# A change to a kernel

A Trainium2 kernel in Tile. Each change is traced through the code before it is run; then its result is given, and at the end why.

## The inputs

From the reference program:

~~~python
D_MODEL = 1024
BATCH = 1
SEQ = 256
DEPTH = 2
EPS = 1e-6
POOL_WINDOWS = (2, 4, 8, 16)
N_POOL_GROUPS = len(POOL_WINDOWS)
POOL_GROUP_DIM = D_MODEL // N_POOL_GROUPS
HEAD_DIM = 64
HEADS_PER_GROUP = D_MODEL // HEAD_DIM
DILATED_PATTERNS = ((128, 1), (512, 4), (2048, 16))
N_ATT_GROUPS = len(DILATED_PATTERNS)
N_HEADS_TOTAL = N_ATT_GROUPS * HEADS_PER_GROUP
Q_WIDTH = N_HEADS_TOTAL * HEAD_DIM
KV_WIDTH = 2 * Q_WIDTH
MERGED_WIDTH = HEADS_PER_GROUP * HEAD_DIM
QBLK = 128
NEG_INF = -1e30
N_BUCKETS = 32
MAX_EXACT = N_BUCKETS // 2
MAX_DISTANCE = 2048
D_FF_DENSE = ((8 * D_MODEL // 3 + 255) // 256) * 256
N_EXPERTS = 8
TOP_K = 2
D_FF_EXPERT = 7 * D_MODEL // 2
MOE_BLOCK = 256
N_A_LAYERS = DEPTH // 2
N_B_LAYERS = DEPTH - N_A_LAYERS
N_DENSE = (DEPTH + 1) // 2
N_MOE = DEPTH // 2
kernel_name = "yoco_pool_dilated_moe_hybrid"
_drawn_inputs = setup_inputs
def setup_inputs(seed: int = 0) -> dict:
    key = jax.random.key(seed)
    ks = jax.random.split(key, 20)
    def nrm(k, shape, fan_in):
        return jax.random.normal(k, shape, jnp.float32) * (fan_in ** -0.5)
    def gain(k, shape):
        return 1.0 + 0.05 * jax.random.normal(k, shape, jnp.float32)
    return {
        "x": jax.random.normal(ks[0], (BATCH, SEQ, D_MODEL), jnp.float32),
        "a_norm": gain(ks[1], (N_A_LAYERS, D_MODEL)),
        "a_proj": nrm(ks[2], (N_A_LAYERS, N_POOL_GROUPS, POOL_GROUP_DIM, POOL_GROUP_DIM), POOL_GROUP_DIM),
        "a_scale": gain(ks[3], (N_A_LAYERS, D_MODEL)),
        "kv_norm": gain(ks[4], (D_MODEL,)),
        "w_kv": nrm(ks[5], (D_MODEL, KV_WIDTH), D_MODEL),
        "b_norm": gain(ks[6], (N_B_LAYERS, D_MODEL)),
        "w_q": nrm(ks[7], (N_B_LAYERS, D_MODEL, Q_WIDTH), D_MODEL),
        "w_o": nrm(ks[8], (N_B_LAYERS, MERGED_WIDTH, D_MODEL), MERGED_WIDTH),
        "rel_bias": 0.5 * jax.random.normal(ks[9], (N_BUCKETS, N_HEADS_TOTAL), jnp.float32),
        "ffn_norm": gain(ks[10], (DEPTH, D_MODEL)),
        "dense_w_gate": nrm(ks[11], (N_DENSE, D_MODEL, D_FF_DENSE), D_MODEL),
        "dense_w_up": nrm(ks[12], (N_DENSE, D_MODEL, D_FF_DENSE), D_MODEL),
        "dense_w_down": nrm(ks[13], (N_DENSE, D_FF_DENSE, D_MODEL), D_FF_DENSE),
        "moe_router": nrm(ks[14], (N_MOE, D_MODEL, N_EXPERTS), D_MODEL),
        "moe_w_gate": nrm(ks[15], (N_MOE, N_EXPERTS, D_MODEL, D_FF_EXPERT), D_MODEL),
        "moe_w_up": nrm(ks[16], (N_MOE, N_EXPERTS, D_MODEL, D_FF_EXPERT), D_MODEL),
        "moe_w_down": nrm(ks[17], (N_MOE, N_EXPERTS, D_FF_EXPERT, D_MODEL), D_FF_EXPERT),
        "final_norm": gain(ks[18], (D_MODEL,)),
    }
def setup_inputs(seed=0):
    import zlib
    import numpy as np
    out = dict(_drawn_inputs(seed))
    spreads = {}
    factors = {'b_norm': 3.869}
    for name, (base, spread) in spreads.items():
        noise = np.random.default_rng([zlib.crc32(name.encode()), seed]).standard_normal(out[name].shape)
        drawn = base * np.exp(spread * noise) if base else spread * noise
        out[name] = __import__('jax').numpy.asarray(drawn.astype(out[name].dtype))
    for name, factor in factors.items():
        out[name] = (out[name] * factor).astype(out[name].dtype)
    return out
~~~

## The kernel

This version passes the check below. Parts that the changes do not touch are left out, as marked.

~~~python
import math
from contextlib import ExitStack
import numpy as np
import concourse.bacc as _bacc
import concourse.bass as bass
import concourse.tile as tile
from concourse import mybir
from concourse._compat import with_exitstack
from concourse.bass_utils import run_bass_kernel_spmd
F32 = mybir.dt.float32
F32R = mybir.dt.float32r
I32 = mybir.dt.int32
U32 = mybir.dt.uint32
AF = mybir.ActivationFunctionType
ALU = mybir.AluOpType
AX = mybir.AxisListType
# ... lines 17 to 22 stand in the diff
T = 256
D = 1024
NK = D // P
FF = 2816
NE = 8
FE = 3584
EPS = 1e-6
# ... lines 30 to 32 left out
NBUCKETS = 32
MAX_EXACT = 16
MAX_DISTANCE = 2048
A_NORM, A_SCALE, KV_NORM, B_NORM, FFN0, FFN1 = 0, 8, 16, 24, 32, 40
SEGS = 5
PHASES = 7
def shape_constants():
# ... lines 40 to 46 stand in the diff
        inside = (t[:, None] <= t[None, :]) & (t[:, None] > t[None, :] - w)
        cnt = np.minimum(t + 1, w).astype(np.float32)
        band[g] = inside.astype(np.float32) / cnt[None, :] - np.eye(T, dtype=np.float32)
    bands = np.concatenate([band[:, :P, :], band[:, P:, P:]], axis=2)
    bands = np.ascontiguousarray(bands.transpose(1, 0, 2))
    delta = (4 * (np.arange(P)[None, :] - 63) + np.arange(PHASES)[:, None] - 3).reshape(-1)
    n = np.maximum(delta, 0)
    nf = np.maximum(n, 1).astype(np.float32)
    large = MAX_EXACT + (np.log(nf / np.float32(MAX_EXACT)) / np.float32(math.log(MAX_DISTANCE / MAX_EXACT))
                         * np.float32(NBUCKETS - MAX_EXACT)).astype(np.int32)
    bucket = np.where(n < MAX_EXACT, n, np.minimum(large, NBUCKETS - 1))
    onehot = (np.arange(NBUCKETS)[:, None] == bucket[None, :]).astype(np.float32)
    mask = np.zeros((48, PHASES * P), np.float32)
    for g, (w, d) in enumerate(PATTERNS):
        ok = (delta >= 0) & (delta % d == 0) & (n // d <= w // d)
        mask[16 * g:16 * g + 16] = np.where(ok, 0.0, NEG)[None, :]
    return misc, bands, onehot, mask
@with_exitstack
def trunk(ctx, tc, x, a_norm, a_proj, a_scale, kv_norm, w_kv, b_norm, w_q, w_o, rel_bias,
          ffn_norm, w_gate, w_up, w_down, moe_router, moe_gate, moe_up, moe_down, final_norm,
# ... lines 67 to 71 left out
    moe_router, moe_gate, moe_up, moe_down = moe_router[0], moe_gate[0], moe_up[0], moe_down[0]
    cst = ctx.enter_context(tc.tile_pool(name="cst", bufs=1))
    small = ctx.enter_context(tc.tile_pool(name="small", bufs=2))
    rawp = ctx.enter_context(tc.tile_pool(name="rawp", bufs=RING))
    whp = ctx.enter_context(tc.tile_pool(name="whp", bufs=4))
    wlp = ctx.enter_context(tc.tile_pool(name="wlp", bufs=4))
    resid = ctx.enter_context(tc.tile_pool(name="resid", bufs=1))
    psA = ctx.enter_context(tc.tile_pool(name="psA", bufs=4, space=PSUM))
    psB = ctx.enter_context(tc.tile_pool(name="psB", bufs=4, space=PSUM))
    dpool = ctx.enter_context(tc.tile_pool(name="dpool", bufs=1, space=DRAM))
    def phase(name, bufs=1, side=None):
        c = ExitStack()
        return c, c.enter_context(tc.tile_pool(name=name, bufs=bufs, side=side, reuse_waits="tile"))
    def bankA(name):
        return psA.tile([P, 512], F32, tag="a", name=name)
    def bankB(name):
        return psB.tile([P, 512], F32, tag="b", name=name)
# ... lines 89 to 91 left out
    def later(n, fn, rank=1):
        serial[0] += 1
        pending.append((clock[0] + n, rank, serial[0], fn))
    def tick():
        clock[0] += 1
        while True:
            due = [p for p in pending if p[0] <= clock[0]]
            if not due:
                break
            due.sort(key=lambda p: p[:3])
            pending.remove(due[0])
            due[0][3]()
# ... lines 104 to 111 stand in the diff
    part_pools = [(whp, wlp)]
    turn = [0]
    def split(raw, name):
        rows, cols = raw.shape[1], raw.shape[2]
        hp_, lp_ = part_pools[turn[0] % len(part_pools)]
        turn[0] += 1
        h = hp_.tile([P, 1024], F32R, tag="wh", name=f"wh_{name}")[:, :rows * cols]
        l = lp_.tile([P, 1024], F32R, tag="wl", name=f"wl_{name}")[:, :rows * cols]
        hv = h.rearrange("p (k n) -> p k n", k=rows)
        lv = l.rearrange("p (k n) -> p k n", k=rows)
        nc.scalar.activation(hv, raw, AF.Copy)
        nc.vector.tensor_sub(lv, raw, hv.bitcast(F32))
        return hv, lv
    def mm3(o, terms, start, stop, weights_first):
        n = len(terms)
        for k, (wh, wl, xh, xl) in enumerate(terms):
            for m, xx in enumerate((xh, xl)):
                a, b = (wh, xx) if weights_first else (xx, wh)
                nc.tensor.matmul(o, a, b, start=start and k == 0 and m == 0, stop=False)
        for k, (wh, wl, xh, xl) in enumerate(terms):
            a, b = (wl, xh) if weights_first else (xh, wl)
# ... lines 133 to 174 stand in the diff
            def mm(wh, wl, j=j):
                mm3(outs(j), [(wh[:, k, :], wl[:, k, :], xh()[:, k, :], xl()[:, k, :]) for k in range(rows)],
                    start, stop, True)
            step(u, lambda raw, j=j: raw[:, :, j * P:(j + 1) * P], f"{name}_{j}", mm, post if j == 1 else None)
    misc = cst.tile([P, 3 * P], F32, name="misc")
    ident = misc[:, 0:P]
    tri = misc[:, P:2 * P]
    iota = misc[:, 2 * P:3 * P]
    vt = cst.tile([P, 48], F32, name="vt")
    ones = cst.tile([P, P], F32, name="ones")
    nc.vector.memset(ones, 1.0)
    mhalf = cst.tile([P, 2], F32, name="mhalf")
    nc.vector.memset(mhalf, -0.5)
    def rstd_of(ss, name):
        v = small.tile([P, 2], F32, tag="rv", name=f"rv_{name}")
        nc.vector.tensor_scalar(v, ss, 1.0 / D, EPS, op0=ALU.mult, op1=ALU.add)
        r = cst.tile([P, 2], F32, name=f"rstd_{name}")
        nc.gpsimd.tensor_tensor(r, v, mhalf, op=ALU.pow)
        return r
    def sum_squares(sq, name):
        sqs = small.tile([P, T], F32, tag="dg", name=f"sqs_{name}", bufs=1)
        nc.vector.tensor_reduce(sqs, sq.rearrange("p k t -> p t k"), axis=AX.X, op=ALU.add)
        return sqs
    def token_rstd(sqs, name):
        ps = bankB(f"ps_st_{name}")
        for i in range(2):
            nc.tensor.matmul(ps[:, i:i + 1], sqs[:, i * P:(i + 1) * P], ones[:, 0:1], start=True, stop=True)
        r = rstd_of(ps[:, 0:2], name)
        dg = small.tile([P, 2, P], F32, tag="dg", name=f"dg_{name}", bufs=1)
# ... lines 204 to 221 left out
    h2 = resid.tile([P, 2, D], F32, name="h2")
    sq = h2.rearrange("p i (k t) -> p (i k) t", t=T)
    hT_ctx, hp = phase("hp", side="right")
    hT = hp.tile([P, NK, T], F32, name="hT")
    px_ctx, xp = phase("xp")
# ... lines 227 to 233 left out
    for off, src in ((A_NORM, a_norm), (A_SCALE, a_scale), (KV_NORM, kv_norm), (B_NORM, b_norm)):
# ... lines 235 to 241 left out
    ss = small.tile([P, 2], F32, tag="ss", name="ss_x")
# ... lines 243 to 246 left out
    for k in range(NK):
        if k % 2 == 0:
            pt = bankB(f"ps_xT{k}")
# ... lines 250 to 299 left out
    def after_first():
# ... lines 301 to 303 left out
        fp = ff["ctx"].enter_context(tc.tile_pool(name="fp", bufs=1, reuse_waits="tile"))
        ff["t"] = ff["ctx"].enter_context(tc.tile_pool(name="ft", bufs=2, reuse_waits="tile"))
        ff["H"] = fp.tile([P, FF // P, T], F32R, name="hH")
        ff["L"] = fp.tile([P, FF // P, T], F32R, name="hL")
    def ffn_block(b):
        c0 = b * 256
        ps = {}
# ... lines 311 to 330 left out
            nc.vector.tensor_sub(ff["L"][:, 2 * b:2 * b + 2, :], u, hh.bitcast(F32))
# ... lines 332 to 339 left out
    def down_block(b):
        pd = {}
        def out(j):
            if j not in pd:
                pd[j] = bankA(f"ps_d{b}_{j}")
            return pd[j][:, :T]
        def done():
            for j in range(2):
                k = 2 * b + j
                nc.vector.tensor_add(hT[:, k, :], pd[j][:, :T], hT[:, k, :])
                gained_pair(ff["akH"], ff["akL"], hT[:, k, :], k, KV_NORM)
            for k in (2 * b, 2 * b + 1):
                nc.scalar.activation(sq[:, k, :], hT[:, k, :], AF.Square)
            if b == D // 256 - 1:
                st["sq"] = sum_squares(sq, "a")
                later(2, lambda: st.__setitem__("pair", token_rstd(st["sq"], "a")))
                later(3, lambda: st.__setitem__("rb", spread_rstd(st["pair"][1], "a")))
                later(6, residual_tokens)
        r0 = 0
        for rows in (8, 8, 6):
            project(w_down[r0 * P:(r0 + rows) * P, b * 256:(b + 1) * 256], rows,
                    lambda r0=r0, rows=rows: ff["H"][:, r0:r0 + rows, :],
                    lambda r0=r0, rows=rows: ff["L"][:, r0:r0 + rows, :],
                    out, r0 == 0, r0 + rows == FF // P, f"d{b}_{r0}", done if r0 + rows == FF // P else None)
            r0 += rows
    for b in range(D // 256):
        down_block(b)
    at_ctx = ExitStack()
# ... lines 368 to 380 stand in the diff
    def residual_tokens():
        for i in range(2):
            for q in range(2):
                pt = bankB(f"ps_h1{i}_{q}")
# ... lines 385 to 390 stand in the diff
        tb = av["ap"].tile([P, 4, SEGS, P], F32, tag="tb", name=f"tb{b}")
        tv = tb.rearrange("p h s c -> p (h s) c")
        for r in range(2):
            for rk in range(2):
                src = bass.AP(tensor=fd.tensor, offset=fd.offset + (4 * b * SEGS * 3 + r + rk) * P,
                              ap=[[1, 64], [3 * P, 4 * SEGS], [1, 64]])
                nc.scalar.dma_start(tv[r * 64:(r + 1) * 64, :, rk * 64:(rk + 1) * 64], src)
        return tb
    SEG_KEYS = (((0, 1), (0, 0), (1, 0), (2, 0)), ((0, 0), (2, 1), (1, 1), (0, 1)))
    def scores(b, h, i, tb, sm):
        nm = f"{b}_{h}_{i}"
        j, q0 = h // 2, 64 * (h % 2)
        pl = bankB(f"ps_l{nm}")
        for s, (g, kt) in enumerate(SEG_KEYS[i]):
            nc.tensor.matmul(pl[:, s * P:(s + 1) * P], kvT["q", g][q0:q0 + 64, j, i * P:(i + 1) * P],
                             kvT["k", g][q0:q0 + 64, j, kt * P:(kt + 1) * P], start=True, stop=True)
        lg = av["at"].tile([P, 512], F32, tag="lg", name=f"lg{nm}", bufs=4)
        mx = av["at"].tile([P, 2], F32, tag="mx", name=f"mx{nm}", bufs=4)
        sl = slice(0, 4) if i == 0 else slice(4, 0, -1)
        nc.vector.tensor_tensor_reduce(out=lg.rearrange("p (s c) -> p s c", s=4),
                                       in0=pl.rearrange("p (s c) -> p s c", s=4), in1=tb[:, h, sl, ::-1],
                                       op0=ALU.add, op1=ALU.max, scale=1.0, scalar=-3e38, accum_out=mx[:, 0:1])
        nc.vector.tensor_scalar(mx[:, 1:2], mx[:, 0:1], -1.0, None, op0=ALU.mult)
        nc.scalar.activation(lg, lg, AF.Exp, bias=mx[:, 1:2], accum_out=sm[:, i, h:h + 1])
        return lg
    def transpose_probs(b, h, i, lg):
        nm = f"{b}_{h}_{i}"
        pt = bankB(f"ps_pT{nm}")
        for c in range(4):
            nc.tensor.transpose(pt[:, c * P:(c + 1) * P], lg[:, c * P:(c + 1) * P], ident)
        prT = st["late"].tile([P, 512], F32, tag="prT", name=f"prT{nm}")
        nc.scalar.activation(prT, pt, AF.Copy)
        return prT
    def attend(b, h, i, prT, pU):
        o = pU[:, i * T + h * 64:i * T + (h + 1) * 64]
# ... lines 426 to 450 stand in the diff
                oh, ol = o["o"]
                for i in range(2):
                    pw = bankA(f"ps_o{b}_{n}_{i}")
                    mm3(pw, [(wh[:, k, :], wl[:, k, :], oh[:, k, i * P:(i + 1) * P], ol[:, k, i * P:(i + 1) * P])
# ... lines 455 to 460 stand in the diff
        c0 = b * 256
        cur = {"b": b, "probs": {}}
        def begin():
            cur["tb"] = bias_tile(b)
            cur["sm"] = av["at"].tile([P, 2, 4], F32, tag="sm", name=f"sm{b}")
            if prev is not None:
                def bank():
                    prev["U"] = bankB(f"ps_U{prev['b']}")
                later(1, bank)
                for n, (h, i) in enumerate(ITEMS):
                    later(1 + n * 3 // 4, lambda h=h, i=i: attend(prev["b"], h, i, prev["probs"][h, i], prev["U"]))
                later(8, lambda: prev.__setitem__("on", merged(prev["b"], prev["U"], prev["sm"])))
                later(10, lambda: prev.__setitem__("o", turn_merged(prev["b"], prev["on"])))
        then(begin)
        def key_query(g, nm, src, xs_):
            box = {}
            def out(j):
                if not box:
                    box["p"] = bankA(f"ps_{nm}{b}_{g}")
                return box["p"][:, j * T:(j + 1) * T]
            def done():
                if "rb" not in st:
                    later(2, done)
                    return
                rb2 = st["rb"].unsqueeze(1).to_broadcast([P, 2, T])
                dst = av["ap"].tile([P, 2, T], F32, tag=f"{nm}T{g}", name=f"{nm}T{b}_{g}")
                pkv = box["p"].rearrange("p (j t) -> p j t", j=2)
                if nm == "k":
                    nc.vector.tensor_mul(dst, pkv, rb2)
                else:
                    nc.vector.scalar_tensor_tensor(dst, pkv, 0.125, rb2, op0=ALU.mult, op1=ALU.mult)
                kvT[nm, g] = dst
# ... lines 493 to 499 left out
        def start_scores():
            def do_scores(h, i):
                lg = scores(b, h, i, cur["tb"], cur["sm"])
                later(1, lambda: cur["probs"].__setitem__((h, i), transpose_probs(b, h, i, lg)), 0)
            for n, (h, i) in enumerate(ITEMS):
                later(n // 2, lambda h=h, i=i: do_scores(h, i))
        then(start_scores)
        def values(g):
            v0 = 3 * D + g * D + c0
            u = unit(w_kv[:, v0:v0 + 256], NK, 256, f"v{b}_{g}")
            pv = {}
            def done():
                vv = av["ap"].tile([P, 2, T], F32, tag=f"v{g}", name=f"vv{b}_{g}")
                for i in range(2):
                    nc.scalar.activation(vv[:, i, :], pv[i][:, :T], AF.Copy, scale=st["pair"][0][:, i:i + 1])
                kvT["v", g] = vv
            for kh in range(2):
                def mm(wh, wl, kh=kh):
                    for i in range(2):
                        if kh == 0:
                            pv[i] = bankA(f"ps_v{b}_{g}_{i}")
                        ts = slice(i * P, (i + 1) * P)
                        mm3(pv[i][:, :T], [(wh[:, k, :], wl[:, k, :], ff["akH"][:, 4 * kh + k, ts],
                                            ff["akL"][:, 4 * kh + k, ts]) for k in range(4)],
                            kh == 0, kh == 1, False)
                step(u, lambda raw, kh=kh: raw[:, 4 * kh:4 * kh + 4, :], f"v{b}_{g}_{kh}", mm,
                     done if kh == 1 else None)
        for g in range(NG):
            values(g)
        return cur
# ... lines 530 to 633 stand in the diff
            for i in range(2):
                nc.tensor.matmul(px[:, c * P:(c + 1) * P], xm[:, i, k * P:(k + 1) * P], oh[:, i, :],
                                 start=(i == 0), stop=(i == 1))
        pxv = px.rearrange("p (c s) -> p c s", c=4)
# ... lines 638 to 644 stand in the diff
        nc.scalar.activation(ohT.rearrange("p i t -> p (i t)"), po[:, :T], AF.Copy)
    def moe_unit(src, acc, xs_, k0, start, stop, name, post=None):
        u = unit(src, 4, 512, name)
        for kk in range(2):
            def mm(wh, wl, kk=kk):
                xh, xl = xs_()
                c = k0 + 2 * kk
                mm3(acc(), [(wh[:, k, :], wl[:, k, :], xh[:, c + k, :], xl[:, c + k, :]) for k in range(2)],
                    start and kk == 0, stop and kk == 1, False)
            step(u, lambda raw, kk=kk: raw[:, 2 * kk:2 * kk + 2, :], f"{name}_{kk}", mm, post if kk == 1 else None)
# ... lines 655 to 662 stand in the diff
            pt = bankB(f"ps_hT{sfx}{e}_{b}")
            for c in range(4):
                nc.tensor.transpose(pt[:, c * P:(c + 1) * P], hs[:, c * P:(c + 1) * P], ident)
            ptv = pt.rearrange("p (c s) -> p c s", c=4)
            hh = hid["H"][:, 4 * b:4 * b + 4, :]
            nc.scalar.activation(hh, ptv, AF.Copy)
            nc.vector.tensor_sub(hid["L"][:, 4 * b:4 * b + 4, :], ptv, hh.bitcast(F32))
        def scatter(yH, yL, n, i):
            ohT = got()[3]
            pz = bankB(f"ps_z{sfx}{e}_{n}_{i}")
# ... lines 673 to 679 stand in the diff
            def acc(w):
                def f():
                    if w not in ps:
                        ps[w] = bankA(f"ps_m{w}{nm}")
# ... lines 684 to 690 stand in the diff
                later(TURN, lambda: turn_hidden(ps["h"], b))
            for w, src, fn in (("g", moe_gate, gate_done), ("u", moe_up, up_done)):
                for kh in range(2):
                    moe_unit(src[e, kh * 512:(kh + 1) * 512, b * 512:(b + 1) * 512], acc(w),
# ... lines 695 to 700 stand in the diff
        def down_half(n):
            box = {}
            def acc():
                if not box:
                    box["p"] = bankA(f"ps_y{sfx}{e}_{n}")
# ... lines 706 to 713 stand in the diff
                    later(2 + i, lambda i=i: scatter(yH, yL, n, i))
            for q in range(FE // 512):
                moe_unit(moe_down[e, q * 512:(q + 1) * 512, n * 512:(n + 1) * 512], acc,
                         lambda: (hid["H"], hid["L"]), 4 * q, q == 0, q == FE // 512 - 1,
# ... lines 718 to 739 stand in the diff
                g = onehots(e, late, "o")
                for q in range(2):
# ... lines 742 to 757 stand in the diff
        "final_norm"]
_CONSTS = ("misc", "band", "onehot", "mask")
def kernel(**inputs):
    arrays = {f"in_{n}_dram": np.ascontiguousarray(inputs[n]) for n in _INS}
    for n, c in zip(_CONSTS, shape_constants()):
        arrays[f"const_{n}_dram"] = c
# ... lines 764 to 766 left out
    out = nc.dram_tensor("out_0_dram", (1, T, D), F32, kind="ExternalOutput").ap()
# ... lines 768 to 772 left out
~~~

## The check

Each version is built for the chip and then run in the instruction-level simulator with its race detector on. The run must end, and the outputs must be finite and agree with the reference within bounds. A version can fail by a data race, a semaphore race, a deadlock, NaN or inf, wrong values, a read of memory that it has not written, or a refusal by the build. The simulator fills memory that was never written with NaN and refuses most reads of bytes that still belong to an earlier tile. Tile gives a tile its slot at its first write; tiles of one tag take their slots in the order in which the code first writes them, while other ready work may be reordered; a deadlock over slots is found when the kernel is built.

## Change 1, to the kernel above

~~~diff
--- before.py
+++ after.py
@@ -17,6 +17,7 @@
 PSUM = bass.MemoryType.PSUM
 DRAM = bass.MemoryType.DRAM
 RING = 9
+XTRA = 4
 AHEAD = 4
 TURN = 2
 P = 128
@@ -40,7 +41,7 @@
     misc = np.zeros((P, 3 * P), np.float32)
     misc[:, 0:P] = np.eye(P)
     misc[:, P:2 * P] = np.triu(np.ones((P, P)), 1)
-    misc[:, 2 * P:] = np.arange(P)[None, :]
+    misc[:, 2 * P:] = np.arange(1, P + 1)[None, :]
     t = np.arange(T)
     band = np.zeros((len(WINDOWS), T, T), np.float32)
     for g, w in enumerate(WINDOWS):
@@ -104,8 +105,8 @@
     def flush():
         while pending:
             tick()
-    def load(src, rows, cols, name):
-        raw = rawp.tile([P, 2048], F32, tag="raw", name=f"raw_{name}")
+    def load(src, rows, cols, name, pool):
+        raw = pool.tile([P, 2048], F32, tag="raw", name=f"raw_{name}")
         v = raw[:, :rows * cols].rearrange("p (k n) -> p k n", k=rows)
         nc.sync.dma_start(v, src.rearrange("(k p) n -> p k n", p=P))
         return v
@@ -133,42 +134,54 @@
             nc.tensor.matmul(o, a, b, start=False, stop=stop and k == n - 1)
     steps = []
     ahead = [2]
+    flow = {"reach": 0, "parts": {}, "now": 0}
     def step(raw_of, cut, name, mm, post=None):
         steps.append((raw_of, cut, name, mm, post))
     def then(fn):
         steps.append((None, None, None, fn, None))
     def unit(src, rows, cols, name):
         kept = []
-        def get():
+        def get(pool=None):
             if not kept:
-                kept.append(load(src, rows, cols, name))
+                kept.append(load(src, rows, cols, name, pool or rawp))
             return kept[0]
         return get
+    def prefetch(counts):
+        fresh = []
+        for raw_of in [e[0] for e in steps[flow["reach"]:] if e[0] is not None]:
+            if raw_of not in fresh:
+                fresh.append(raw_of)
+        for pool, n in counts:
+            for raw_of in fresh[:n]:
+                raw_of(pool)
+            del fresh[:n]
+    def split_ahead(want):
+        m = flow["now"]
+        while m < len(steps) and want >= 0:
+            raw_of, cut, name = steps[m][:3]
+            if raw_of is not None:
+                if m >= flow["reach"]:
+                    flow["parts"][m] = split(cut(raw_of()), name)
+                    flow["reach"] = m + 1
+                want -= 1
+            m += 1
     def run():
-        parts = {}
-        reach = 0
-        queue = list(steps)
-        steps.clear()
-        for n, (raw_of, cut, name, mm, post) in enumerate(queue):
+        n = 0
+        while n < len(steps):
+            raw_of, cut, name, mm, post = steps[n]
+            flow["now"] = n
             if raw_of is None:
                 mm()
-                continue
-            want = ahead[0]
-            m = n
-            while m < len(queue) and want >= 0:
-                if queue[m][0] is not None:
-                    if m >= reach:
-                        parts[m] = split(cut_of(queue[m]), queue[m][2])
-                        reach = m + 1
-                    want -= 1
-                m += 1
-            mm(*parts.pop(n))
-            tick()
-            if post is not None:
-                post()
+            else:
+                split_ahead(ahead[0])
+                mm(*flow["parts"].pop(n))
+                tick()
+                if post is not None:
+                    post()
+            n += 1
         flush()
-    def cut_of(entry):
-        return entry[1](entry[0]())
+        steps.clear()
+        flow.update(reach=0, now=0)
     def project(src, rows, xh, xl, outs, start, stop, name, post=None):
         u = unit(src, rows, 256, name)
         for j in range(2):
@@ -368,13 +381,19 @@
     av = {}
     def start_attention():
         ff["ctx"].close()
+        aqp = at_ctx.enter_context(tc.tile_pool(name="aqp", bufs=1, reuse_waits="tile"))
         ap = av["ap"] = at_ctx.enter_context(tc.tile_pool(name="ap", bufs=1, reuse_waits="tile"))
         av["at"] = at_ctx.enter_context(tc.tile_pool(name="at", bufs=2, reuse_waits="tile"))
-        av["aqH"] = ap.tile([P, NK, T], F32R, name="aqH")
-        av["aqL"] = ap.tile([P, NK, T], F32R, name="aqL")
+        av["one"] = ap
+        av["aqH"] = aqp.tile([P, NK, T], F32R, name="aqH")
+        av["aqL"] = aqp.tile([P, NK, T], F32R, name="aqL")
         for k in range(NK):
             later(1 + k // 4, lambda k=k: gained_pair(av["aqH"], av["aqL"], hT[:, k, :], k, B_NORM))
     then(start_attention)
+    wr = cst.tile([P, NK, NE], F32, name="wr")
+    def router_weights():
+        nc.scalar.dma_start(wr, moe_router.rearrange("(k p) e -> p k e", p=P))
+        nc.vector.tensor_mul(wr, wr, vt[:, FFN1:FFN1 + NK].unsqueeze(2).to_broadcast([P, NK, NE]))
     NG = len(PATTERNS)
     kvT = {}
     late_ctx = ExitStack()
@@ -385,6 +404,7 @@
                 for c in range(4):
                     nc.tensor.transpose(pt[:, c * P:(c + 1) * P], hT[:, 4 * q + c, i * P:(i + 1) * P], ident)
                 nc.scalar.activation(h2[:, i, q * 512:(q + 1) * 512], pt, AF.Copy)
+        router_weights()
         hT_ctx.close()
         st["late"] = late_ctx.enter_context(tc.tile_pool(name="late", bufs=8, side="right", reuse_waits="tile"))
     def bias_tile(b):
@@ -426,25 +446,25 @@
         for s, (g, kt) in enumerate(SEG_KEYS[i]):
             nc.tensor.matmul(o, prT[:, s * P:(s + 1) * P], kvT["v", g][:, kt, h * 64:(h + 1) * 64],
                              start=(s == 0), stop=(s == 3))
-    def merged(b, pU, sm):
+    def merged(b, pU, sm, pool=None):
         nc.vector.reciprocal(sm, sm)
-        on = av["at"].tile([P, 2, 4, 64], F32, tag="on", name=f"on{b}", bufs=1)
+        on = (pool or av["one"]).tile([P, 2, 4, 64], F32, tag="on", name=f"on{b}")
         nc.vector.tensor_mul(on, pU.rearrange("p (i h d) -> p i h d", i=2, h=4),
                              sm.unsqueeze(3).to_broadcast([P, 2, 4, 64]))
         return on
-    def turn_merged(b, on):
+    def turn_merged(b, on, pool=None):
         po = bankB(f"ps_oT{b}")
         uf = on.rearrange("p i h d -> p i (h d)")
         for j in range(2):
             for i in range(2):
                 nc.tensor.transpose(po[:, j * T + i * P:j * T + (i + 1) * P], uf[:, i, j * P:(j + 1) * P], ident)
         pov = po.rearrange("p (j t) -> p j t", j=2)
-        oh = av["at"].tile([P, 2, T], F32R, tag="oh", name=f"oh{b}", bufs=1)
-        ol = av["at"].tile([P, 2, T], F32R, tag="ol", name=f"ol{b}", bufs=1)
+        oh = (pool or av["one"]).tile([P, 2, T], F32R, tag="oh", name=f"oh{b}")
+        ol = (pool or av["one"]).tile([P, 2, T], F32R, tag="ol", name=f"ol{b}")
         nc.scalar.activation(oh, pov, AF.Copy)
         nc.vector.tensor_sub(ol, pov, oh.bitcast(F32))
         return oh, ol
-    def out_proj(b, o):
+    def out_proj(b, o, done=None):
         u = unit(w_o[b * 256:(b + 1) * 256, :], 2, D, f"o{b}")
         for n in range(2):
             def mm(wh, wl, n=n):
@@ -455,6 +475,8 @@
                              for k in range(2)], True, True, False)
                     hs = h2[:, i, n * 512:(n + 1) * 512]
                     nc.vector.tensor_add(hs, hs, pw)
+                    if done is not None:
+                        done(n, i)
             step(u, lambda raw, n=n: raw[:, :, n * 512:(n + 1) * 512], f"o{b}_{n}", mm)
     ITEMS = [(h, i) for h in range(4) for i in range(2)]
     def attention_block(b, prev):
@@ -530,104 +552,139 @@
     prev = None
     for b in range(4):
         prev = attention_block(b, prev)
+    mo = {}
+    mo_ctx = ExitStack()
+    rt_ctx = ExitStack()
+    def moe_pool(name, bufs, side, ctx=mo_ctx):
+        return ctx.enter_context(tc.tile_pool(name=name, bufs=bufs, side=side, reuse_waits="tile"))
     def last_merge():
         flush()
         pU = bankB("ps_U3")
         for h, i in ITEMS:
             attend(3, h, i, prev["probs"][h, i], pU)
-        prev["o"] = turn_merged(3, merged(3, pU, prev["sm"]))
+        late_ctx.close()
+        mp = mo["mp"] = moe_pool("mp", 1, "right")
+        on = merged(3, pU, prev["sm"], moe_pool("r0", 1, "right", rt_ctx))
+        at_ctx.close()
+        px_ctx.close()
+        rt = moe_pool("rt", 1, "right", rt_ctx)
+        xtra_ctx = mo["xtra"] = ExitStack()
+        xtra = moe_pool("xtra", XTRA, "left", xtra_ctx)
+        prev["o"] = turn_merged(3, on, rt)
+        grow = mo["grow"] = mp.tile([P, D], F32, name="grow")
+        nc.scalar.dma_start(grow, ffn_norm[1:2, :].to_broadcast([P, D]))
+        prefetch([(rawp, RING + 1), (xtra, XTRA)])
+        mo["xm"] = mp.tile([P, 2, D], F32, name="xm")
+        mo["h2T"] = rt.tile([P, NK, T], F32, name="h2T")
+        mo["sq"] = rt.tile([P, 512], F32, name="sq_m")
+        mo["ss"] = mp.tile([P, 2, 2], F32, name="ss_m")
+        for nm in ("sel", "both", "gat", "pos"):
+            mo[nm] = mp.tile([P, 2, NE], F32, name=nm)
     then(last_merge)
-    out_proj(3, prev)
-    with tc.manual_schedule():
-        run()
-    late_ctx.close()
-    at_ctx.close()
-    px_ctx.close()
-    mo_ctx, mp = phase("mp")
-    rt_ctx, rt = phase("rt")
-    frow = rt.tile([P, D], F32, name="frow")
-    nc.scalar.dma_start(frow, ffn_norm[1:2, :].to_broadcast([P, D]))
-    fin = mp.tile([P, D], F32, name="fin")
-    nc.scalar.dma_start(fin, final_norm.unsqueeze(0).to_broadcast([P, D]))
-    xm = mp.tile([P, 2, D], F32, name="xm")
-    ssm = small.tile([P, 2], F32, tag="ss", name="ss_m")
-    for i in range(2):
-        nc.scalar.activation(xm[:, i, :], h2[:, i, :], AF.Square, accum_out=ssm[:, i:i + 1])
-    rm = rstd_of(ssm, "m")
-    h2T = rt.tile([P, NK, T], F32, name="h2T")
-    for k in range(NK):
-        if k % 2 == 0:
-            pt = bankB(f"ps_h2T{k}")
-        for i in range(2):
-            o = (k % 2) * T + i * P
-            nc.tensor.transpose(pt[:, o:o + P], h2[:, i, k * P:(k + 1) * P], ident)
-        if k % 2 == 1:
-            nc.vector.tensor_copy(h2T[:, k - 1:k + 1, :], pt.rearrange("p (k t) -> p k t", k=2))
-    wr = rt.tile([P, NK, NE], F32, name="wr")
-    nc.scalar.dma_start(wr, moe_router.rearrange("(k p) e -> p k e", p=P))
-    nc.vector.tensor_mul(wr, wr, vt[:, FFN1:FFN1 + NK].unsqueeze(2).to_broadcast([P, NK, NE]))
-    pr = bankB("ps_route")
-    lgt = mp.tile([P, 2, NE], F32, name="lgt")
-    sel = mp.tile([P, 2, 2, NE], F32, name="sel")
-    both = mp.tile([P, 2, NE], F32, name="both")
-    gat = mp.tile([P, 2, NE], F32, name="gat")
-    for i in range(2):
-        for k in range(NK):
-            nc.tensor.matmul(pr[:, i * NE:(i + 1) * NE], h2T[:, k, i * P:(i + 1) * P], wr[:, k, :],
-                             start=(k == 0), stop=(k == NK - 1))
-    for i in range(2):
-        nc.vector.tensor_scalar(lgt[:, i, :], pr[:, i * NE:(i + 1) * NE], rm[:, i:i + 1], None, op0=ALU.mult)
-        top = small.tile([P, NE], F32, tag="top", name=f"top{i}")
-        idx = small.tile([P, NE], U32, tag="idx", name=f"idx{i}")
-        idf = small.tile([P, NE], F32, tag="idf", name=f"idf{i}")
-        nc.vector.max(top, lgt[:, i, :])
-        nc.vector.max_index(idx, top, lgt[:, i, :])
-        nc.vector.tensor_copy(idf, idx)
-        for c in range(2):
-            nc.vector.tensor_scalar(sel[:, i, c, :], iota[:, :NE], idf[:, c:c + 1], None, op0=ALU.is_equal)
-        nc.vector.tensor_add(both[:, i, :], sel[:, i, 0, :], sel[:, i, 1, :])
-        gv = small.tile([P, 4], F32, tag="gv", name=f"gv{i}")
-        nc.vector.tensor_sub(gv[:, 0:1], top[:, 1:2], top[:, 0:1])
-        nc.scalar.activation(gv[:, 1:2], gv[:, 0:1], AF.Exp)
-        nc.vector.tensor_scalar(gv[:, 2:3], gv[:, 1:2], 1.0, None, op0=ALU.add)
-        nc.vector.reciprocal(gv[:, 2:3], gv[:, 2:3])
-        nc.vector.tensor_mul(gv[:, 3:4], gv[:, 1:2], gv[:, 2:3])
-        nc.vector.tensor_scalar(gat[:, i, :], sel[:, i, 0, :], gv[:, 2:3], None, op0=ALU.mult)
-        nc.vector.scalar_tensor_tensor(gat[:, i, :], sel[:, i, 1, :], gv[:, 3:4], gat[:, i, :],
-                                       op0=ALU.mult, op1=ALU.add)
-    pc = bankB("ps_rank")
-    nc.tensor.matmul(pc[:, 0:NE], tri, both[:, 0, :], start=True, stop=True)
-    nc.tensor.matmul(pc[:, NE:2 * NE], tri, both[:, 1, :], start=True, stop=False)
-    nc.tensor.matmul(pc[:, NE:2 * NE], ones, both[:, 0, :], start=False, stop=True)
-    pos = mp.tile([P, 2, NE], F32, name="pos")
-    nc.vector.scalar_tensor_tensor(pos, pc[:, :2 * NE].rearrange("p (i e) -> p i e", i=2), 1.0, both,
-                                   op0=ALU.add, op1=ALU.mult)
-    nc.vector.tensor_scalar(pos, pos, -1.0, None, op0=ALU.add)
-    pn = bankB("ps_count")
-    for i in range(2):
-        nc.tensor.matmul(pn[:, :NE], ones, both[:, i, :], start=(i == 0), stop=(i == 1))
-    cnt = mp.tile([P, NE + 1], F32, name="cnt")
-    nc.vector.tensor_copy(cnt[:, :NE], pn[:, :NE])
-    nc.vector.tensor_reduce(cnt[:, NE:NE + 1], cnt[:, :NE], axis=AX.X, op=ALU.max)
-    cnt_i = mp.tile([P, NE + 1], I32, name="cnt_i")
-    nc.vector.tensor_copy(cnt_i, cnt)
-    for i in range(2):
-        nc.vector.scalar_tensor_tensor(xm[:, i, :], h2[:, i, :], rm[:, i:i + 1], frow,
-                                       op0=ALU.mult, op1=ALU.mult)
-    rt_ctx.close()
-    m2_ctx, mt = phase("mt", 2)
-    m3_ctx, more = phase("more", 2)
-    part_pools[:] = [(whp, wlp), (whp, wlp), (more, more)]
+    def turn_half(n, i):
+        pt = bankB(f"ps_h2T{n}_{i}")
+        for c in range(4):
+            nc.tensor.transpose(pt[:, c * P:(c + 1) * P], h2[:, i, n * 512 + c * P:n * 512 + (c + 1) * P], ident)
+        nc.scalar.activation(mo["h2T"][:, 4 * n:4 * n + 4, i * P:(i + 1) * P],
+                             pt.rearrange("p (c t) -> p c t", c=4), AF.Copy)
+    def gain_half(n, i):
+        sl = slice(n * 512, (n + 1) * 512)
+        nc.vector.tensor_mul(mo["xm"][:, i, sl], h2[:, i, sl], mo["grow"][:, sl])
+    def square_half(n, i, ss):
+        nc.scalar.activation(mo["sq"], h2[:, i, n * 512:(n + 1) * 512], AF.Square, accum_out=ss[:, n, i:i + 1])
+    def half_done(n, i):
+        if n == 0:
+            square_half(n, i, mo["ss"])
+            gain_half(n, i)
+        elif i == 0:
+            turn_half(0, 0)
+            turn_half(0, 1)
+    out_proj(3, prev, half_done)
+    def route():
+        mp = mo["mp"]
+        sel, both, gat, pos = (mo[k] for k in ("sel", "both", "gat", "pos"))
+        h2T, ss = mo["h2T"], mo["ss"]
+        pr = [bankB(f"ps_route{i}") for i in range(2)]
+        for i in range(2):
+            turn_half(1, i)
+        for i in range(2):
+            square_half(1, i, ss)
+        sst = small.tile([P, 2], F32, tag="ss", name="sst_m")
+        nc.vector.tensor_add(sst, ss[:, 0, :], ss[:, 1, :])
+        rm = mo["rm"] = rstd_of(sst, "m")
+        top, idf = [], []
+        for i in range(2):
+            for k in range(NK):
+                nc.tensor.matmul(pr[i][:, :NE], h2T[:, k, i * P:(i + 1) * P], wr[:, k, :],
+                                 start=(k == 0), stop=(k == NK - 1))
+            lg = small.tile([P, NE], F32, tag="lgt", name=f"lgt{i}")
+            nc.vector.tensor_copy(lg, pr[i][:, :NE])
+            top.append(small.tile([P, NE], F32, tag="top", name=f"top{i}"))
+            idx = small.tile([P, NE], U32, tag="idx", name=f"idx{i}")
+            idf.append(small.tile([P, NE], F32, tag="idf", name=f"idf{i}"))
+            nc.vector.max(top[i], lg)
+            nc.vector.max_index(idx, top[i], lg)
+            nc.vector.tensor_scalar(idf[i], idx, 1.0, None, op0=ALU.add)
+            nc.vector.tensor_scalar(sel[:, i, :], iota[:, :NE], idf[i][:, 0:1], None, op0=ALU.is_equal)
+            nc.vector.scalar_tensor_tensor(both[:, i, :], iota[:, :NE], idf[i][:, 1:2], sel[:, i, :],
+                                           op0=ALU.is_equal, op1=ALU.add)
+            gain_half(1, i)
+        pc = bankB("ps_rank")
+        nc.tensor.matmul(pc[:, 0:NE], tri, both[:, 0, :], start=True, stop=True)
+        nc.tensor.matmul(pc[:, NE:2 * NE], tri, both[:, 1, :], start=True, stop=False)
+        nc.tensor.matmul(pc[:, NE:2 * NE], ones, both[:, 0, :], start=False, stop=True)
+        nc.vector.scalar_tensor_tensor(pos, pc[:, :2 * NE].rearrange("p (i e) -> p i e", i=2), 1.0, both,
+                                       op0=ALU.add, op1=ALU.mult)
+        rt_ctx.close()
+        mo["m1"] = moe_pool("m1", 1, "right")
+        got.append(onehots(0, pos, ""))
+        for q in range(2):
+            gather(0, got[0], q, "")
+        pn = bankB("ps_count")
+        for i in range(2):
+            nc.tensor.matmul(pn[:, :NE], ones, both[:, i, :], start=(i == 0), stop=(i == 1))
+        cnt = mp.tile([P, NE + 1], F32, name="cnt")
+        nc.vector.tensor_copy(cnt[:, :NE], pn[:, :NE])
+        nc.vector.tensor_reduce(cnt[:, NE:NE + 1], cnt[:, :NE], axis=AX.X, op=ALU.max)
+        mo["cnt"] = mp.tile([P, NE + 1], I32, name="cnt_i")
+        nc.vector.tensor_copy(mo["cnt"], cnt)
+        for i in range(2):
+            gv = small.tile([P, 4], F32, tag="gv", name=f"gv{i}")
+            nc.vector.tensor_scalar(gv[:, 0:1], top[i][:, 1:2], top[i][:, 0:1], rm[:, i:i + 1],
+                                    op0=ALU.subtract, op1=ALU.mult)
+            nc.scalar.activation(gv[:, 1:2], gv[:, 0:1], AF.Exp)
+            nc.vector.tensor_scalar(gv[:, 2:3], gv[:, 1:2], 1.0, None, op0=ALU.add)
+            nc.vector.reciprocal(gv[:, 2:3], gv[:, 2:3])
+            nc.vector.tensor_mul(gv[:, 3:4], gv[:, 1:2], gv[:, 2:3])
+            nc.vector.tensor_sub(gv[:, 2:3], gv[:, 2:3], gv[:, 3:4])
+            nc.vector.tensor_scalar(gat[:, i, :], both[:, i, :], gv[:, 3:4], None, op0=ALU.mult)
+            nc.vector.scalar_tensor_tensor(gat[:, i, :], sel[:, i, :], gv[:, 2:3], gat[:, i, :],
+                                           op0=ALU.mult, op1=ALU.add)
+        ahead[0] = AHEAD
+    def open_rest():
+        mo["xtra"].close()
+        mo["m2"] = moe_pool("m2", 2, "left")
+        more = moe_pool("more", 2, "left")
+        part_pools[:] = [(whp, wlp), (whp, wlp), (more, more)]
+        nc.scalar.dma_start(mo["grow"], final_norm.unsqueeze(0).to_broadcast([P, D]))
+    got = []
+    then(route)
     def onehots(e, slot, sfx):
-        oh = mt.tile([P, 2, P], F32, tag="oh", name=f"oh{sfx}{e}")
-        for i in range(2):
-            nc.vector.tensor_scalar(oh[:, i, :], iota, slot[:, i, e:e + 1], None, op0=ALU.is_equal)
-        xeH = mt.tile([P, NK, P], F32R, tag="xeH", name=f"xeH{sfx}{e}")
-        xeL = mt.tile([P, NK, P], F32R, tag="xeL", name=f"xeL{sfx}{e}")
-        ohT = mt.tile([P, 2, P], F32R, tag="ohT", name=f"ohT{sfx}{e}")
-        return oh, xeH, xeL, ohT
+        m1 = mo["m1"]
+        oh = m1.tile([P, 2, P], F32, tag="oh", name=f"oh{sfx}{e}")
+        oh1 = m1.tile([P, 2, P], F32, tag="oh1", name=f"oh1{sfx}{e}")
+        for i in range(2):
+            nc.vector.tensor_scalar(oh[:, i, :], iota, slot[:, i, e:e + 1], mo["rm"][:, i:i + 1],
+                                    op0=ALU.is_equal, op1=ALU.mult)
+        for i in range(2):
+            nc.vector.tensor_scalar(oh1[:, i, :], iota, slot[:, i, e:e + 1], None, op0=ALU.is_equal)
+        xeH = m1.tile([P, NK, P], F32R, tag="xeH", name=f"xeH{sfx}{e}")
+        xeL = m1.tile([P, NK, P], F32R, tag="xeL", name=f"xeL{sfx}{e}")
+        ohT = m1.tile([P, 2, P], F32R, tag=f"ohT{e % 2}", name=f"ohT{sfx}{e}")
+        return oh, xeH, xeL, ohT, oh1
     def gather(e, got, q, sfx):
-        oh, xeH, xeL, ohT = got
+        oh, xeH, xeL = got[:3]
+        xm = mo["xm"]
         px = bankB(f"ps_x{sfx}{e}_{q}")
         for c in range(4):
             k = 4 * q + c
@@ -638,7 +695,7 @@
         nc.scalar.activation(xeH[:, 4 * q:4 * q + 4, :], pxv, AF.Copy)
         nc.vector.tensor_sub(xeL[:, 4 * q:4 * q + 4, :], pxv, xeH[:, 4 * q:4 * q + 4, :].bitcast(F32))
     def turn_onehots(e, got, sfx):
-        oh, ohT = got[0], got[3]
+        oh, ohT = got[4], got[3]
         po = bankB(f"ps_oh{sfx}{e}")
         for i in range(2):
             nc.tensor.transpose(po[:, i * P:(i + 1) * P], oh[:, i, :], ident)
@@ -655,8 +712,8 @@
     def expert(e, got, sfx, next_expert=None):
         hid = {}
         def begin():
-            hid["H"] = mt.tile([P, FE // P, P], F32R, tag="heH", name=f"heH{sfx}{e}", bufs=1)
-            hid["L"] = mt.tile([P, FE // P, P], F32R, tag="heL", name=f"heL{sfx}{e}", bufs=1)
+            hid["H"] = mo["m1"].tile([P, FE // P, P], F32R, tag="heH", name=f"heH{sfx}{e}")
+            hid["L"] = mo["m1"].tile([P, FE // P, P], F32R, tag="heL", name=f"heL{sfx}{e}")
             later(3, lambda: turn_onehots(e, got(), sfx))
         then(begin)
         def turn_hidden(hs, b):
@@ -673,7 +730,7 @@
             nc.tensor.matmul(pz, ohT[:, i, :], yH, start=True, stop=False)
             nc.tensor.matmul(pz, ohT[:, i, :], yL, start=False, stop=True)
             hsl = h2[:, i, n * 512:(n + 1) * 512]
-            nc.vector.scalar_tensor_tensor(hsl, pz, gat[:, i, e:e + 1], hsl, op0=ALU.mult, op1=ALU.add)
+            nc.vector.scalar_tensor_tensor(hsl, pz, mo["gat"][:, i, e:e + 1], hsl, op0=ALU.mult, op1=ALU.add)
         def hidden_block(b):
             nm = f"{sfx}{e}_{b}"
             ps = {}
@@ -684,7 +741,7 @@
                     return ps[w]
                 return f
             def gate_done():
-                hs = ps["h"] = mt.tile([P, 512], F32, tag="hs", name=f"hs{nm}")
+                hs = ps["h"] = mo["m1"].tile([P, 512], F32, tag=f"hs{b % 2}", name=f"hs{nm}")
                 nc.scalar.activation(hs, ps["g"], AF.Silu)
             def up_done():
                 nc.vector.tensor_mul(ps["h"], ps["h"], ps["u"])
@@ -695,6 +752,8 @@
                              lambda: (got()[1], got()[2]), 4 * kh, kh == 0, kh == 1, f"m{w}{nm}_{kh}",
                              fn if kh == 1 else None)
         for b in range(FE // 512):
+            if e == 0 and b == 4 and not sfx:
+                then(open_rest)
             hidden_block(b)
         if next_expert is not None:
             then(next_expert)
@@ -706,8 +765,8 @@
                 return box["p"]
             def done():
                 py = box["p"]
-                yH = mt.tile([P, 512], F32R, tag="yH", name=f"yH{sfx}{e}_{n}")
-                yL = mt.tile([P, 512], F32R, tag="yL", name=f"yL{sfx}{e}_{n}")
+                yH = mo["m2"].tile([P, 512], F32R, tag="yH", name=f"yH{sfx}{e}_{n}")
+                yL = mo["m2"].tile([P, 512], F32R, tag="yL", name=f"yL{sfx}{e}_{n}")
                 nc.scalar.activation(yH, py, AF.Copy)
                 nc.vector.tensor_sub(yL, py, yH.bitcast(F32))
                 for i in range(2):
@@ -718,22 +777,26 @@
                          f"md{sfx}{e}_{n}_{q}", done if q == FE // 512 - 1 else None)
         for n in range(2):
             down_half(n)
-    got = [onehots(0, pos, "")]
-    for q in range(2):
-        gather(0, got[0], q, "")
     for e in range(NE):
         def next_expert(e=e):
-            got.append(onehots(e + 1, pos, ""))
+            got.append(onehots(e + 1, mo["pos"], ""))
             for q in range(2):
                 later(4 + 3 * q, lambda q=q: gather(e + 1, got[e + 1], q, ""))
         expert(e, lambda e=e: got[e], "", next_expert if e + 1 < NE else None)
-    ahead[0] = AHEAD
     with tc.manual_schedule():
         run()
+    cnt_i = mo["cnt"]
+    sso = mo["mp"].tile([P, 2, 2], F32, name="ss_o")
+    def final_squares(name):
+        sqo = mo["m1"].tile([P, 512], F32, tag="hs0", name=f"sq_o{name}")
+        for n in range(2):
+            for i in range(2):
+                nc.scalar.activation(sqo, h2[:, i, n * 512:(n + 1) * 512], AF.Square, accum_out=sso[:, n, i:i + 1])
+    final_squares("m")
     top_count = nc.values_load(cnt_i[0:1, NE:NE + 1], min_val=0, max_val=T)
     with tc.If(top_count > P):
-        late = mp.tile([P, 2, NE], F32, name="late")
-        nc.vector.tensor_scalar(late, pos, -float(P), None, op0=ALU.add)
+        late = mo["mp"].tile([P, 2, NE], F32, name="late")
+        nc.vector.tensor_scalar(late, mo["pos"], -float(P), None, op0=ALU.add)
         for e in range(NE):
             count = nc.values_load(cnt_i[0:1, e:e + 1], min_val=0, max_val=T)
             with tc.If(count > P):
@@ -742,16 +805,17 @@
                     gather(e, g, q, "o")
                 expert(e, lambda g=g: g, "o")
                 run()
-    sso = small.tile([P, 2], F32, tag="ss", name="ss_o")
+        final_squares("l")
+    sst = small.tile([P, 2], F32, tag="ss", name="sst_o")
+    nc.vector.tensor_add(sst, sso[:, 0, :], sso[:, 1, :])
+    ro = rstd_of(sst, "o")
+    xo = mo["xm"]
     for i in range(2):
-        nc.scalar.activation(xm[:, i, :], h2[:, i, :], AF.Square, accum_out=sso[:, i:i + 1])
-    ro = rstd_of(sso, "o")
-    for i in range(2):
-        nc.vector.scalar_tensor_tensor(xm[:, i, :], h2[:, i, :], ro[:, i:i + 1], fin, op0=ALU.mult, op1=ALU.mult)
+        nc.vector.scalar_tensor_tensor(xo[:, i, :], h2[:, i, :], ro[:, i:i + 1], mo["grow"],
+                                       op0=ALU.mult, op1=ALU.mult)
         for r in range(2):
-            nc.sync.dma_start(out.rearrange("(m i r) d -> i r m d", i=2, r=2)[i, r], xm[r * 64:(r + 1) * 64, i, :])
-    m3_ctx.close()
-    m2_ctx.close()
+            eng = nc.sync if r == 0 else nc.scalar
+            eng.dma_start(out.rearrange("(m i r) d -> i r m d", i=2, r=2)[i, r], xo[r * 64:(r + 1) * 64, i, :])
     mo_ctx.close()
 _INS = ["x", "a_norm", "a_proj", "a_scale", "kv_norm", "w_kv", "b_norm", "w_q", "w_o", "rel_bias", "ffn_norm",
         "dense_w_gate", "dense_w_up", "dense_w_down", "moe_router", "moe_w_gate", "moe_w_up", "moe_w_down",
~~~

### Trace

1. The hunks in order.
 - `XTRA`; `iota` now holds 1..128.
 - `load` takes a pool.
 - `run` keeps `steps`, `flow["reach"]`, `flow["parts"]`; `prefetch` and `split_ahead` are new.
 - `aqH`/`aqL` go to pool `aqp`; `wr` moves to `cst` and is filled in `residual_tokens`.
 - `on`, `oh`, `ol` move to `ap`, or `r0`/`rt` for block 3; `out_proj` gains `done`.
 - `last_merge` closes `late`, `at`, `xp` and opens `mp`, `r0`, `rt`, `xtra`; routing becomes step `route`; `open_rest` swaps `xtra` for `m2` and `more`.
 - Expert tiles go to `m1` (bufs=1) with `oh1`, `ohT0/1`, `hs0/1`; gates and slots are recomputed.
 - The tail uses `ss_o`, `grow`, `xm`, and two DMA queues.

2. Slots. `pos` = (rank + 1) * both without the subtraction: 0 for unselected tokens, rank + 1 otherwise. `iota` 1..128 matches ranks 0..127 and never 0. `late` = pos - 128 gives 1..128 for ranks 128..255 and at most 0 otherwise. `idf` = idx + 1 matches `iota[:, :NE]` = 1..8. Consistent.

3. Gates. `rm` > 0, so raw logits keep their order. gv0 = (top1 - top0) * rm, gv3 is the second weight and gv2 becomes w0 - w1. Then both*w1 + sel*(w0 - w1) gives w0 on the first choice and w1 on the second. Correct.

4. Scaling. `xm` holds h2*grow without rm; `oh` carries rm per token partition, so `gather` yields the normalised rows. The scatter needs plain ones: `oh, ohT = got[4], got[3]` takes `oh1`. Closed.

5. Who writes before `route` reads? `half_done`: n=0 squares and gains each i; at n=1, i=0 it turns half 0 for both i. `route` turns, squares and gains half 1. `h2T` rows 0..3 and 4..7, `ss[:, 0/1, i]` and all of `xm` are written before the logits, `sst` and the gather. `wr` is written at `residual_tokens`, long before. Both `pr` tiles get their banks only at their first matmul. Complete.

6. Are pools closed too early? Every attend and merge of block 2 has run before `flush()`, during block 3's key and query steps, and the attends of block 3 are traced before `late_ctx.close()`. `sm` is read by `merged` before `at_ctx.close()`; `values` of block 3 used `akH` before `px_ctx.close()`. `on` lives in `r0`, `oh`/`ol` in `rt`, both closed only in `route`, after the o3 steps and the logits. Closing `rt_ctx` undoes `rt` then `r0`, in stack order on the right. Closed.

7. Is `xtra` closed before its last reader? Each hidden block uses 4 units. The prefetch places units 1..10 in `rawp` and 11..14 in `xtra`. `then(open_rest)` stands before b=4, after units 1..16 have been consumed. Units 13 and 14 belong to b=3, so their splits precede the close.

8. `prefetch([(rawp, RING + 1), ...])`: ten loads into nine slots? At the last `values` step `ahead` is 2, so that step, o3_0 and o3_1 are split and reach stands after o3_1. All ten units are therefore new. Load 9 can take o3's slot, whose splits are already traced. Load 10 needs load 1's slot, whose splits come later in code, at o3_0 (part 0) and o3_1 (part 1). Is that a cycle? The load sits on the sync queue; the splits are on ScalarE and VectorE and need only load 1, which is ahead on sync, and `wh`/`wl` slots freed by matmuls. What queues behind load 10 on sync is units 11..14, not needed until b=2. The engines run independent streams and synchronise only through semaphores (the Trainium skill, "Trainium Architecture"), so the wait resolves. A scheduler that placed all engines in one strict code order would stop here; the printed lines do not show that `tc.manual_schedule()` does so.

9. `ahead[0] = AHEAD` is set in `route`, before `more` opens. With `part_pools` still only (whp, wlp), bufs=4, each step n wants parts n..n+4, five tiles. Split n+4 waits for the matmuls of step n, traced right after it. Those matmuls need part n (split earlier), `xeH`/`xeL` and a bankA whose readers are already traced, hence nothing behind split n+4 on ScalarE or VectorE. First trip: parts 0 and 1 are made during o3; at step 0 parts 2, 3, 4 are made and part 4 waits on matmul 0. Middle: part 20 waits on matmul 16. From b=4 on, the extra 2 buffers make six. It is the same kind of wait as in step 8, with no cycle among engine queues, under the same reservation.

10. Single buffers in `m1`. `oh`/`oh1` of e+1 are written at `next_expert`, after gather(e) and turn_onehots(e). `xeH` of e+1 is written at tick 4, after all gate and up matmuls of e are traced. Scatters of e read `ohT{e%2}` beside the other tag for e+1. `hs0`/`hs1` alternate; the turn is 2 ticks after `up_done`, well before b+2. heH of e+1 follows e's down matmuls. All in order.

11. Space in expert 0, in bytes: rawp 73728, whp and wlp 32768, resid 8192, xtra 32768, mp about 12800, m1 45056 (2048 + 8192 + 2048 + 28672 + 4096): 205312. The limit is about 212992, leaving 7680. The printed `cst` tiles come to about 2.7K and `small` to about 1.5K; the rest is in omitted lines. In `last_merge`, mp + r0 = 14848 replaces late's 16384. After `open_rest`, m2 8192 + more 16384 = 24576 is below 32768. No overflow is shown.

12. The tail. `grow` is reloaded after every `gain_half`; Tile orders the write after those reads. `xm` is overwritten after the last gather. `ss_o` is written before the If and again in it after any overflow. `flow` is reset, so `run()` in the If starts clean, and `not sfx` keeps `open_rest` out. Operands: GpSimd touches only SBUF, no VectorE operation takes two PSUM tensors, and each pair of pointer scalars is fp32. Legal.

13. Weighing: values, pool lifetimes and buffers all close. The riskiest new accesses are the tenth `rawp` load and the fifth `wh` part, each waiting for a slot whose reader stands later in the code; they close because `mm(*flow["parts"].pop(n))` and the o3-step splits depend on nothing behind the waiting queues. A build-time slot deadlock is the remaining doubt; the forecast is a pass.

Verdict before the run: it passes the check (chance of passing: 66 in 100).

### Result

The version passed the check.

## Why change 1 passed

A near version deadlocked:

~~~text
DeadlockException: Deadlock detected!
Tile hso0_0_14429 (needed by I-14326, BassTileConditionalBlock from kernel.py::802) is waiting for a slot of tag 'hs0' of pool 'm1' (bufs=1); all of that tag's slots are held by sq_o_14290.
If the tiles on a line above must be live at the same time, raise bufs= for their tag or give some of them another tag.
  line 832, in kernel: with tile.TileContext(nc) as tc:
~~~

From that version to this one:

~~~diff
--- before.py
+++ after.py
@@ -788,10 +788,10 @@
     cnt_i = mo["cnt"]
     sso = mo["mp"].tile([P, 2, 2], F32, name="ss_o")
-    sqo = mo["m1"].tile([P, 512], F32, tag="hs0", name="sq_o")
-    def final_squares():
+    def final_squares(name):
+        sqo = mo["m1"].tile([P, 512], F32, tag="hs0", name=f"sq_o{name}")
         for n in range(2):
             for i in range(2):
                 nc.scalar.activation(sqo, h2[:, i, n * 512:(n + 1) * 512], AF.Square, accum_out=sso[:, n, i:i + 1])
-    final_squares()
+    final_squares("m")
     top_count = nc.values_load(cnt_i[0:1, NE:NE + 1], min_val=0, max_val=T)
     with tc.If(top_count > P):
@@ -806,5 +806,5 @@
                 expert(e, lambda g=g: g, "o")
                 run()
-        final_squares()
+        final_squares("l")
     sst = small.tile([P, 2], F32, tag="ss", name="sst_o")
     nc.vector.tensor_add(sst, sso[:, 0, :], sso[:, 1, :])
~~~

The riskiest spot is tag `hs0` of pool `m1`, opened by `mo["m1"] = moe_pool("m1", 1, "right")`: one slot. Besides `gate_done`, which takes `tag=f"hs{b % 2}"`, the scratch of `final_squares` uses it, before `tc.If(top_count > P)` and again at the end of its body.

In the passing version `final_squares` makes its own tile on each call, `name=f"sq_o{name}"`. The "m" tile has its last write before the If and can give up the slot; the overflow experts' `hs` tiles follow; the "l" tile comes after them. The lifetimes follow one another.

The near version made one `sqo` outside the function and wrote it in both calls. That tile stayed live from before the If to the end of its body. `expert(e, lambda g=g: g, "o")`, between the two, needs `hs0` for its block 0. The message says so: `hso0_0_14429`, needed by the `BassTileConditionalBlock`, waits for a slot of 'hs0' (bufs=1), "all of that tag's slots are held by sq_o_14290".

The stated slot rule says only when a tile takes its slot; the rest is read from the message: a tile holds its slot at least until its last access, and the inner conditional block (`kernel.py::802`, the `tc.If(count > P)`), scheduled as one unit, cannot get the slot from a holder whose last access, in the second `final_squares()`, comes after that block. The build fails whether or not any count exceeds 128.

On a chip. No chip run of this version is shown, and a pass in the simulator leaves that open.

The trace in hindsight. The forecast was right, but no step closes the place where the near version broke. Step 10 lists the single buffers of `m1` and, for `hs0`, names only the `hs` tiles of the hidden blocks; `sq_o`, the further user of `hs0`, is missing. Step 12 follows `ss_o` across the If, not the scratch tile beside it. Step 13 ranks the tenth `rawp` load and the fifth `wh` part as riskiest.

The sum of step 11 recounts to 205312, leaving about 7,500 of about 212,800.

The result settles the slot doubt of steps 8 and 9 and the space in left-out lines. Step 6 rests on the left-out place where `akH` is allocated. Whether the test's counts enter the overflow branch is not shown.

To carry over. When a scratch tile borrows a one-slot tag and is used both before a Tile conditional and inside it, check whether it is one tile or a fresh one per use, and whether anything in the body needs that tag in between.
